# A change to a kernel

A Trainium2 kernel in Tile for eight cores. Each change is traced through the code before it is run; then its result is given, and at the end why.

## The reference

~~~python
import jax, jax.numpy as jnp
from jax import lax
import numpy as np
D_MODEL = 1024
BATCH = 1
SEQ = 1024
DEPTH = 1
GRID_W = 64
N_ATT_HEADS = 8
ATT_HEAD_DIM = 64
D_ATT = N_ATT_HEADS * ATT_HEAD_DIM
WIN_H_MAX = 8
WIN_W = 16
Q_BLOCK_W = 16
KV_BLOCK_W = Q_BLOCK_W + WIN_W
N_COL_BLOCKS = GRID_W // Q_BLOCK_W
D_REC = D_MODEL
N_REC_BLOCKS = 16
REC_BLOCK = D_REC // N_REC_BLOCKS
CONV_W = 4
LRU_C = 8.0
N_DIR = 2
D_FF = 4 * D_MODEL
EPS = 1e-6
D_IN = 3 * D_ATT + 2 * D_REC + 2 * D_MODEL
SPLITS = [int(v) for v in np.cumsum([D_ATT, D_ATT, D_ATT, D_REC, D_REC, D_MODEL])]
kernel_name = "hybrid_natten_rglru_gated_encoder"
def rms_norm(x, g):
    x32 = x.astype(jnp.float32)
    y = x32 * lax.rsqrt(jnp.mean(x32 * x32, axis=-1, keepdims=True) + EPS)
    return (y * g.astype(jnp.float32)).astype(x.dtype)
def neighbourhood_attention(q, k, v, rpb):
    b, s, h, dh = q.shape
    rows = s // GRID_W
    kh = min(WIN_H_MAX, rows)
    r = np.arange(rows)
    row_start = np.clip(r - kh // 2, 0, rows - kh)
    row_idx = row_start[:, None] + np.arange(kh)[None, :]
    n = np.arange(N_COL_BLOCKS)
    col_start = np.clip(n * Q_BLOCK_W - WIN_W // 2, 0, GRID_W - KV_BLOCK_W)
    col_idx = col_start[:, None] + np.arange(KV_BLOCK_W)[None, :]
    qc = n[:, None] * Q_BLOCK_W + np.arange(Q_BLOCK_W)[None, :]
    win_start = np.clip(qc - WIN_W // 2, 0, GRID_W - WIN_W)
    kc = col_idx[:, None, :]
    valid = (kc >= win_start[..., None]) & (kc < win_start[..., None] + WIN_W)
    d_row = row_idx - r[:, None] + (WIN_H_MAX - 1)
    d_col = np.clip(kc - qc[..., None], -(WIN_W - 1), WIN_W - 1) + (WIN_W - 1)
    scale = ATT_HEAD_DIM ** -0.5
    q_blk = (q * scale).reshape(b, rows, N_COL_BLOCKS, Q_BLOCK_W, h, dh).transpose(0, 4, 1, 2, 3, 5)
    k_grid = k.reshape(b, rows, GRID_W, h, dh).transpose(0, 3, 1, 2, 4)
    v_grid = v.reshape(b, rows, GRID_W, h, dh).transpose(0, 3, 1, 2, 4)
    ri = row_idx[:, None, :, None]
    ci = col_idx[None, :, None, :]
    kg = k_grid[:, :, ri, ci]
    vg = v_grid[:, :, ri, ci]
    scores = jnp.einsum('bhrnqd,bhrnikd->bhrnqik', q_blk, kg).astype(jnp.float32)
    bias = rpb.astype(jnp.float32)[:, d_row[:, None, None, :, None], d_col[None, :, :, None, :]]
    scores = scores + bias[None]
    scores = jnp.where(valid[:, :, None, :], scores, -1e30)
    probs = jax.nn.softmax(scores, axis=(-2, -1)).astype(v.dtype)
    out = jnp.einsum('bhrnqik,bhrnikd->bhrnqd', probs, vg)
    return out.transpose(0, 2, 3, 4, 1, 5).reshape(b, s, h * dh)
def centred_depthwise_conv(u, w, bias):
    s = u.shape[1]
    left = CONV_W // 2
    right = CONV_W - 1 - left
    up = jnp.pad(u, ((0, 0), (left, right), (0, 0)))
    out = bias
    for j in range(CONV_W):
        out = out + up[:, j:j + s] * w[j]
    return out
def block_diag_linear(u, w, b):
    bsz, s, c = u.shape
    ub = u.reshape(bsz, s, N_REC_BLOCKS, REC_BLOCK)
    return jnp.einsum('bsnc,ncd->bsnd', ub, w).reshape(bsz, s, c) + b
def rg_lru(u, w_a, b_a, w_i, b_i, lam, reverse):
    r_gate = jax.nn.sigmoid(block_diag_linear(u, w_a, b_a)).astype(jnp.float32)
    i_gate = jax.nn.sigmoid(block_diag_linear(u, w_i, b_i))
    log_a = -LRU_C * r_gate * jax.nn.softplus(-lam.astype(jnp.float32))
    a = jnp.exp(log_a)
    mult = jnp.sqrt(jnp.maximum(-jnp.expm1(2.0 * log_a), 0.0))
    bx = mult * (i_gate * u).astype(jnp.float32)
    def combine(c1, c2):
        a1, b1 = c1
        a2, b2 = c2
        return a1 * a2, a2 * b1 + b2
    _, h = lax.associative_scan(combine, (a, bx), axis=1, reverse=reverse)
    return h.astype(u.dtype)
def setup_float32(seed: int = 0) -> dict:
    key = jax.random.key(0)
    ks = jax.random.split(key, 20)
    f32 = jnp.float32
    nrm = lambda k, shape, fan_in: jax.random.normal(k, shape, f32) * (fan_in ** -0.5)
    x = jax.random.normal(ks[0], (BATCH, SEQ, D_MODEL), f32)
    ln1_g = 1.0 + 0.05 * jax.random.normal(ks[1], (DEPTH, D_MODEL), f32)
    w_in = nrm(ks[2], (DEPTH, D_MODEL, D_IN), D_MODEL)
    b_in = 0.02 * jax.random.normal(ks[3], (DEPTH, D_IN), f32)
    rpb = 0.02 * jax.random.normal(ks[4], (DEPTH, N_ATT_HEADS, 2 * WIN_H_MAX - 1, 2 * WIN_W - 1), f32)
    w_att_o = nrm(ks[5], (DEPTH, D_ATT, D_MODEL), D_ATT)
    conv_w = nrm(ks[6], (DEPTH, CONV_W, D_REC), CONV_W)
    conv_b = 0.02 * jax.random.normal(ks[7], (DEPTH, D_REC), f32)
    w_rg_a = nrm(ks[8], (DEPTH, N_DIR, N_REC_BLOCKS, REC_BLOCK, REC_BLOCK), REC_BLOCK)
    b_rg_a = 0.02 * jax.random.normal(ks[9], (DEPTH, N_DIR, D_REC), f32)
    w_rg_i = nrm(ks[10], (DEPTH, N_DIR, N_REC_BLOCKS, REC_BLOCK, REC_BLOCK), REC_BLOCK)
    b_rg_i = 0.02 * jax.random.normal(ks[11], (DEPTH, N_DIR, D_REC), f32)
    a_c = jax.random.uniform(ks[12], (DEPTH, N_DIR, D_REC), f32, 0.9, 0.999)
    a0 = a_c ** (1.0 / LRU_C)
    lru_lambda = jnp.log(a0) - jnp.log1p(-a0)
    w_rec_o = nrm(ks[13], (DEPTH, D_REC, D_MODEL), D_REC)
    w_out = nrm(ks[14], (DEPTH, D_MODEL, D_MODEL), D_MODEL)
    ln2_g = 1.0 + 0.05 * jax.random.normal(ks[15], (DEPTH, D_MODEL), f32)
    w_ff1 = nrm(ks[16], (DEPTH, D_MODEL, D_FF), D_MODEL)
    w_ff2 = nrm(ks[17], (DEPTH, D_FF, D_MODEL), D_FF)
    lnf_g = 1.0 + 0.05 * jax.random.normal(ks[18], (D_MODEL,), f32)
    return {"x": x, "ln1_g": ln1_g, "w_in": w_in, "b_in": b_in, "rpb": rpb,
            "w_att_o": w_att_o, "conv_w": conv_w, "conv_b": conv_b,
            "w_rg_a": w_rg_a, "b_rg_a": b_rg_a, "w_rg_i": w_rg_i, "b_rg_i": b_rg_i,
            "lru_lambda": lru_lambda, "w_rec_o": w_rec_o, "w_out": w_out,
            "ln2_g": ln2_g, "w_ff1": w_ff1, "w_ff2": w_ff2, "lnf_g": lnf_g}
def reference_float32(x, ln1_g, w_in, b_in, rpb, w_att_o, conv_w, conv_b, w_rg_a, b_rg_a,
              w_rg_i, b_rg_i, lru_lambda, w_rec_o, w_out, ln2_g, w_ff1, w_ff2, lnf_g):
    b, s, _ = x.shape
    for l in range(DEPTH):
        h = rms_norm(x, ln1_g[l])
        z = h @ w_in[l] + b_in[l]
        q, k, v, u, y_branch, g_att, g_rec = jnp.split(z, SPLITS, axis=-1)
        q = q.reshape(b, s, N_ATT_HEADS, ATT_HEAD_DIM)
        k = k.reshape(b, s, N_ATT_HEADS, ATT_HEAD_DIM)
        v = v.reshape(b, s, N_ATT_HEADS, ATT_HEAD_DIM)
        y_att = neighbourhood_attention(q, k, v, rpb[l]) @ w_att_o[l]
        u = centred_depthwise_conv(u, conv_w[l], conv_b[l])
        h_fwd = rg_lru(u, w_rg_a[l, 0], b_rg_a[l, 0], w_rg_i[l, 0], b_rg_i[l, 0], lru_lambda[l, 0], False)
        h_bwd = rg_lru(u, w_rg_a[l, 1], b_rg_a[l, 1], w_rg_i[l, 1], b_rg_i[l, 1], lru_lambda[l, 1], True)
        y_rec = ((h_fwd + h_bwd) * jax.nn.gelu(y_branch)) @ w_rec_o[l]
        mixed = jax.nn.sigmoid(g_att) * y_att + jax.nn.sigmoid(g_rec) * y_rec
        x = x + mixed @ w_out[l]
        h2 = rms_norm(x, ln2_g[l])
        x = x + jnp.square(jax.nn.relu(h2 @ w_ff1[l])) @ w_ff2[l]
    return rms_norm(x, lnf_g)
_drawn_inputs = setup_float32
def setup_float32(seed=0):
    import zlib
    import numpy as np
    out = dict(_drawn_inputs(seed))
    spreads = {}
    factors = {'rpb': 37.053, 'b_rg_a': 34.065, 'b_rg_i': 25.203}
    for name, (base, spread) in spreads.items():
        noise = np.random.default_rng([zlib.crc32(name.encode()), seed]).standard_normal(out[name].shape)
        drawn = base * np.exp(spread * noise) if base else spread * noise
        out[name] = __import__('jax').numpy.asarray(drawn.astype(out[name].dtype))
    for name, factor in factors.items():
        out[name] = (out[name] * factor).astype(out[name].dtype)
    return out
def setup_inputs():
    return {k: jnp.asarray(v).astype(jnp.bfloat16) for k, v in setup_float32(0).items()}
def reference(**inputs):
    out = reference_float32(**{k: v.astype(jnp.float32) for k, v in inputs.items()})
    return jax.tree.map(lambda v: v.astype(jnp.bfloat16), out)
~~~

## The kernel

This version passes the check below. Lines that stand in the diff are not repeated here, as marked.

~~~python
import concourse.bass as bass
from concourse import mybir
from concourse.masks import make_identity
BF = mybir.dt.bfloat16
F32 = mybir.dt.float32
AF = mybir.ActivationFunctionType
OP = mybir.AluOpType
AX = mybir.AxisListType
C8 = ("core_a", "core_b", "hbm")
EPS = 1e-6
NEG = -1e30
def input_shard_spec():
    return {
        "x": (None, C8, None),
        "rpb": (None, C8, None, None),
        "conv_w": (None, None, C8),
        "conv_b": (None, C8),
        "w_rg_a": (None, None, C8, None, None),
        "b_rg_a": (None, None, C8),
        "w_rg_i": (None, None, C8, None, None),
        "b_rg_i": (None, None, C8),
        "lru_lambda": (None, None, C8),
    }
def kernel(tc, ins, outs):
    nc = tc.nc
    G = [list(range(8))]
    V, S, T, P = nc.vector, nc.scalar, nc.tensor, nc.gpsimd
    import contextlib
    es = contextlib.ExitStack()
    with es:
        es.enter_context(tc.manual_schedule())
# ... lines 32 to 43 stand in the diff
                              reason="weight load pacing")
        attR = keep.tile([64, 8, 128], BF, name="attR")
        recR = keep.tile([128, 8, 128], BF, name="recR")
        gaR = keep.tile([128, 8, 128], BF, name="gaR")
        grR = keep.tile([128, 8, 128], BF, name="grR")
        xs = keep.tile([128, 1024], BF, name="xs")
        ident = keep.tile([128, 128], BF, name="ident")
        ident2 = keep.tile([128, 128], BF, name="ident2")
        cols = keep.tile([128, 48], F32, name="cols")
        halfc = keep.tile([128, 48], F32, name="halfc")
        ssq = keep.tile([128, 8], F32, name="ssq")
        epst = keep.tile([128, 1], F32, name="epst")
        quart = keep.tile([128, 1], F32, name="quart")
        bq8 = keep.tile([128, 1], F32, name="bq8")
        sp = keep.tile([128, 4, 2], F32, name="sp")
        n4 = keep.tile([128, 2], F32, name="n4")
        sm = keep.tile([128, 8, 4], F32, name="sm")
        fin = keep.tile([128, 8], F32, name="fin")
        rows1 = p1.tile([8, 128], BF, name="rows1")
        rows = p1.tile([48, 128], BF, name="rows")
        diagr = p1.tile([128, 128], BF, name="diagr")
        junk = p1.tile([128, 1024], BF, name="junk")
        zero = p1.tile([128, 512], BF, name="zero")
        hown = p1.tile([128, 8, 128], BF, name="hown")
        diag = p1.tile([128, 4, 128], BF, name="diag")
        wg = p1.tile([128, 4, 128], BF, name="wg")
        sel = p1.tile([128, 4, 2, 128], BF, name="sel")
        wqk = p1.tile([128, 8, 2, 64], BF, name="wqk")
        wv = p1.tile([128, 8, 64], BF, name="wv")
        vnat = p1.tile([128, 8, 64], BF, name="vnat")
        upad = p1.tile([128, 1028], BF, name="upad")
        bias_ = [p1.tile([128, 1552], BF, name=f"bias{h}") for h in range(2)]
        bias = [b[:, 0:1536].rearrange("p (n k) -> p n k", n=4) for b in bias_]
        qT = p1.tile([64, 1024], BF, name="qT")
        kT = p1.tile([64, 1024], BF, name="kT")
        vsb = p1.tile([128, 4, 4, 64], BF, name="vsb")
        prs = [p1.tile([128, 384], BF, name=f"pr{i}") for i in range(4)]
        pTs = [p1.tile([128, 3, 128], BF, name=f"pT{i}") for i in range(4)]
        attT = p1.tile([64, 1024], BF, name="attT")
        ta = [p1.tile([128, 1024], F32, name=f"ta{d}") for d in range(2)]
        ti = [p1.tile([128, 1024], BF, name=f"ti{d}") for d in range(2)]
        a2 = [p1.tile([128, 1024], F32, name=f"a2{d}") for d in range(2)]
        wu = p1.tile([128, 1024], F32, name="wu")
        uc = p1.tile([128, 1024], BF, name="uc")
        gy = p1.tile([128, 1024], BF, name="gy")
        rec = p1.tile([128, 1024], BF, name="rec")
        wi = [p1.tile([128, 8, 128], BF, name=f"wi{s}") for s in range(4)]
        hT = [p1.tile([128, 8, 256], BF, name=f"hT{j}") for j in range(4)]
        gt = [junk, p1.tile([128, 1024], BF, name="gt1")]
        watt = wm.tile([128, 4, 1024], BF, name="watt", offset=0)
        wrec = wm.tile([128, 8, 1024], BF, name="wrec", offset=8192)
        wout = wm.tile([128, 8, 1024], BF, name="wout", offset=24576)
        w1 = [wp.tile([128, 8, 512], BF, name=f"w1_{m}") for m in range(8)]
        tb = dram.tile([4, 16, 15, 32], BF, name="tb")
        neg = rec[0:64, 0:480]
        V.memset(neg, NEG)
        V.memset(epst[:], EPS)
        V.memset(rows[:], 0.0)
        V.memset(zero[:], 0.0)
# ... lines 103 to 158 stand in the diff
            return bass.AP(tensor=tap.tensor, offset=tap.offset + off, ap=dims)
        def rpap(off, dims):
            return bass.AP(tensor=rp.tensor, offset=rp.offset + off, ap=dims)
        CS, NS = 480, 7680
        for n in (1, 2):
            nc.sync.dma_start(out=tbap(n * NS, [[CS + 1, 16], [32, 15], [1, 16]]),
                              in_=rpap(7, [[0, 16], [31, 15], [1, 16]]))
        nc.sync.dma_start(out=tbap(0, [[32, 15], [CS, 8], [1, 16]]),
                          in_=rpap(15, [[31, 15], [-1, 8], [1, 16]]))
        nc.sync.dma_start(out=tbap(8 * CS, [[CS + 1, 8], [32, 15], [1, 16]]),
                          in_=rpap(7, [[0, 8], [31, 15], [1, 16]]))
        nc.sync.dma_start(out=tbap(3 * NS + 8, [[CS + 1, 8], [32, 15], [1, 16]]),
# ... lines 171 to 176 stand in the diff
                nc.gpsimd.dma_start(
                    out=wg[b * 64:(b + 1) * 64, 2 * gi:2 * gi + 2, b * 64:(b + 1) * 64],
                    in_=ins[nm][0][:, b].rearrange("d c e -> c d e"),
                )
        for h in range(2):
            V.memset(bias_[h][:], NEG)
            for rl in range(8):
# ... lines 184 to 190 stand in the diff
        pst = psum.tile([128, 48], BF, tag="bank", name="pst")
        T.transpose(pst[:], rows[:], ident[0:48, 0:48])
        V.tensor_copy(cols[:, 0:16], pst[:, 0:16])
        V.tensor_copy(cols[:, 24:48], pst[:, 24:48])
        V.tensor_scalar(halfc[:, 0:16], cols[:, 0:16], 0.5, None, OP.mult)
        V.tensor_scalar(bq8[:], cols[:, 0:1], 0.125, None, OP.mult)
        lam = cols[:, 14:16]
        V.tensor_scalar(sp[:, 0], lam, -1.0, 0.0, OP.mult, OP.max)
        V.scalar_tensor_tensor(sp[:, 1], lam, -1.0, lam, OP.mult, OP.min)
        for j in range(4):
            V.tensor_scalar(diag[:, j, :], ident[:], cols[:, 5 + j:6 + j], None, OP.mult)
        S.activation(sp[:, 1], sp[:, 1], AF.Exp)
        S.activation(sp[:, 2], sp[:, 1], AF.Ln, bias=1.0)
        V.tensor_tensor(sp[:, 3], sp[:, 0], sp[:, 2], OP.add)
# ... lines 205 to 211 stand in the diff
            for par in range(2):
                P.tensor_copy(sel[:, n, par, par * 64:(par + 1) * 64].rearrange("p (r c) -> p r c", r=2),
                              ident[:].rearrange("p (r c) -> p r c", r=2)[:, :, c0:c0 + 32])
        P.tensor_scalar(ident2[:], ident[:], 2.0, None, OP.mult)
        for j in range(4):
            cc.wait_inc(cc.sems[j], inc, acquire=[hT[j][:]])
        def zmm(ps, w, j, n, kk):
            return T.matmul(ps[:].rearrange("p (a b) -> p a b", a=4), w,
                            hT[j][:, 4 * n:4 * n + 4, kk * 128:(kk + 1) * 128],
                            start=(j == 0 and kk == 0), stop=(j == 3 and kk == 1))
        Ms = [lambda k: wi[0][:, k, :], lambda k: wqk[:, k].rearrange("p s c -> p (s c)")]
        zps = [[bank(f"z{m}{n}") for n in range(2)] for m in range(2)]
        for j in range(4):
            for m in range(2):
                for n in range(2):
                    for kk in range(2):
                        zmm(zps[m][n], Ms[m](2 * j + kk), j, n, kk)
# ... lines 229 to 236 stand in the diff
            return d
        ld(wv[:], w_qkv[:, :, 2, bass.ds(pid * 64, 64)], gathered)
        for s in range(1, 4):
# ... lines 240 to 251 stand in the diff
            sl = slice(n * 512, (n + 1) * 512)
            S.activation(qT[:, sl].rearrange("p (m r c) -> p r m c", m=4, r=8)[:, ::-1],
                         zps[1][n][0:64, :].rearrange("p (r m c) -> p r m c", r=8, m=4), AF.Identity, bias=bq8[0:64], scale=0.125)
            S.activation(kT[:, sl], zps[1][n][64:128, :], AF.Identity, bias=cols[64:128, 0:1])
        for n in range(2):
            cb = bank(f"cv{n}")
            for j in range(4):
                T.matmul(cb[:], diag[:, j, :], upad[:, n * 512 + j:n * 512 + j + 512], start=(j == 0), stop=(j == 3))
            V.tensor_scalar(uc[:, n * 512:(n + 1) * 512], cb[:], cols[:, 9:10], None, OP.add)
        vb = bank("vb")
        def vproj(r0):
            for R in range(r0, r0 + 4):
                for k in range(8):
                    j, kk = divmod(k, 2)
                    T.matmul(vb[:, R * 64:(R + 1) * 64], hT[j][:, R, kk * 128:(kk + 1) * 128], wv[:, k, :],
                             start=(k == 0), stop=(k == 7))
        cstart = [0, 8, 24, 32]
# ... lines 269 to 287 stand in the diff
                T.transpose(pt_[:, t, :], pr[:, t * 128:(t + 1) * 128], ident[:])
            V.tensor_copy(pTs[i % 4][:], pt_[:])
        def pv(i):
            h, n = divmod(i, 4)
            if n == 0:
                avs[h] = bank(f"av{h}")
            for t in range(3):
                T.matmul(avs[h][0:64, n * 128:(n + 1) * 128], vsb[:, h + t, n, :], pTs[i % 4][:, t, :],
                         start=(t == 0), stop=(t == 2))
        def attout(h):
            V.tensor_scalar(
                attT[:, h * 512:(h + 1) * 512].rearrange("p (r n c) -> p n r c", r=8, n=4)[:, :, ::-1],
                avs[h][0:64, :].rearrange("p (n r c) -> p n r c", n=4, r=8), cols[0:64, 32:33], None, OP.add)
        def gates(d):
            for dst, gi in ((ta[d], 0), (ti[d], 1)):
                for n in range(2):
                    sl = slice(n * 512, (n + 1) * 512)
# ... lines 305 to 333 stand in the diff
                n = 2 * n2 + nn
                for par in range(2):
                    T.matmul(vk[:, nn * 256:(nn + 1) * 256].rearrange("p (g d) -> p g d", g=4), sel[:, n, par, :],
                             vnat[:].rearrange("p (g t) d -> p g t d", t=2)[:, :, par, :],
# ... lines 338 to 393 stand in the diff
        w2 = [p2.tile([128, 4, 1024], BF, name=f"w2_{g}") for g in range(8)]
        lnf = p2.tile([128, 1024], BF, name="lnf")
        attK = p2.tile([128, 4, 128], BF, name="attK")
        mix = p2.tile([128, 8, 128], BF, name="mix")
        t1 = [p2.tile([128, 256], F32, name=f"t1{g}") for g in range(4)]
        t2 = [p2.tile([128, 256], F32, name=f"t2{g}") for g in range(2)]
        x2 = p2.tile([128, 1024], F32, name="x2")
        x2b = p2.tile([128, 1024], BF, name="x2b")
        x2T = p2.tile([128, 8, 128], BF, name="x2T")
        junk2 = p2.tile([128, 512], BF, name="junk2")
        act = wm.tile([128, 32, 128], BF, name="act", offset=0)
# ... lines 405 to 424 stand in the diff
        for g in range(4):
            yr = bank(f"yr{g}")
            for m in (2 * g, 2 * g + 1):
# ... lines 428 to 435 stand in the diff
                for k in ks:
                    T.matmul(po[n][:], mix[:, k, :], wout[:, k, n * 512:(n + 1) * 512], start=False, stop=(k == 7))
# ... lines 438 to 444 stand in the diff
                            cols[:, 24 + 2 * q:26 + 2 * q].unsqueeze(2).broadcast_to([128, 2, 128]), OP.mult)
        for n in range(2):
            sl = slice(n * 512, (n + 1) * 512)
            V.tensor_scalar(x2[:, sl], po[n][:], 0.5, None, OP.mult)
            S.activation(junk2[:], x2[:, sl], AF.Square, accum_out=ssq[:, 3 + n:4 + n])
        V.tensor_tensor(ssq[:, 3:4], ssq[:, 3:4], ssq[:, 4:5], OP.add)
        V.tensor_scalar(ssq[:, 3:4], ssq[:, 3:4], 1.0 / 1024, EPS, OP.mult, OP.add)
        V.reciprocal(ssq[:, 5:6], ssq[:, 3:4])
        for mg in range(8):
            fb = bank(f"f{mg}")
            for mi in range(4):
                for k in range(8):
                    T.matmul(fb[:, mi * 128:(mi + 1) * 128], w1[mg][:, k, mi * 128:(mi + 1) * 128], x2T[:, k, :],
                             start=(k == 0), stop=(k == 7))
            rl_ = rls[mg % 2]
            S.activation(rl_[:], fb[:], AF.Relu)
            V.tensor_tensor(act[:, 4 * mg:4 * mg + 4].rearrange("p a b -> p (a b)"), rl_[:], rl_[:], OP.mult)
        S.activation(fin[:, 3:4], epst[:], AF.Sqrt)
        y = wm.tile([128, 1024], F32, name="y", offset=8192)
        yl = wm.tile([128, 1024], F32, name="yl", offset=12288)
        ob = wm.tile([128, 1024], BF, name="ob", offset=16384)
        allo = wm.tile([128, 8, 1024], BF, name="allo", offset=18432)
        pf = [bank(f"pf{n}") for n in range(2)]
        def ff2(n, k):
            T.matmul(pf[n][:], act[:, k, :], w2[k // 4][:, k % 4, n * 512:(n + 1) * 512], start=(k == 0), stop=(k == 31))
        for k in range(24):
            for n in range(2):
                ff2(n, k)
        for n in range(2):
            sl = slice(n * 512, (n + 1) * 512)
            for k in range(24, 32):
                ff2(n, k)
            V.scalar_tensor_tensor(y[:, sl], pf[n][:], ssq[:, 5:6], x2[:, sl], OP.mult, OP.add)
            S.activation(junk2[:], y[:, sl], AF.Square, accum_out=ssq[:, 6 + n:7 + n])
            (P if n == 0 else V).tensor_tensor(yl[:, sl], y[:, sl], lnf[:, sl], OP.mult)
        V.tensor_tensor(fin[:, 0:1], ssq[:, 6:7], ssq[:, 7:8], OP.add)
        S.activation(fin[:, 1:2], fin[:, 0:1], AF.Sqrt, scale=1.0 / 1024, bias=epst[:])
        V.reciprocal(fin[:, 2:3], fin[:, 1:2])
        S.activation(ob[:, 0:512], yl[:, 0:512], AF.Copy, scale=fin[:, 2:3])
        V.tensor_scalar(ob[:, 512:1024], yl[:, 512:1024], fin[:, 2:3], None, OP.mult)
        with tc.collective(replica_groups=G, shared_outs=[allo[:]], sems=1) as c2:
            inc = c2.remote_dma_broadcast_einops(allo[:], ob[:], remote_sem=c2.sems[0], repeat="R p f -> S p R f")
            c2.wait_inc(c2.sems[0], inc, acquire=[allo[:]])
        nc.sync.dma_start(out=outs[0][0].rearrange("(k p) c -> p k c", p=128), in_=allo[:])
~~~

## The check

Each version is built for the chip and then run in the instruction-level simulator with its race detector on. The run must end, and the outputs must be finite and agree with the reference within bounds. A version can fail by a data race, a semaphore race, a deadlock, NaN or inf, wrong values, a read of memory that it has not written, or a refusal by the build. The simulator fills memory that was never written with NaN and refuses most reads of bytes that still belong to an earlier tile. Tile gives a tile its slot at its first write; tiles of one tag take their slots in the order in which the code first writes them, while other ready work may be reordered; a deadlock over slots is found when the kernel is built.

## Change 1, to the kernel above

~~~diff
--- before.py
+++ after.py
@@ -32,12 +32,14 @@
         wp = es.enter_context(tc.sbuf_pool(name="wp", bufs=1))
         wm = es.enter_context(tc.sbuf_pool(name="wm", bufs=1))
         keep = es.enter_context(tc.sbuf_pool(name="keep", bufs=1))
-        psum = es.enter_context(tc.psum_pool(name="psum", bufs=8))
+        psum = es.enter_context(tc.psum_pool(name="psum", bufs=5))
         dram = es.enter_context(tc.tile_pool(name="dram", bufs=1, space=bass.MemoryType.DRAM))
         ph1 = tc.sbuf_pool(name="ph1", bufs=1)
         p1 = ph1.__enter__()
         def bank(name):
             return psum.tile([128, 512], F32, tag="bank", name=name)
+        def scbank(name):
+            return psum.tile([128, 512], F32, tag="sc", bufs=3, name=name)
         def after(inst, other):
             tc.add_manual_dep(inst.ins, other.ins.name,
                               mybir.DependencyInfo(mybir.DependencyClass.Sync, mybir.DependencyReason.DATA),
@@ -103,56 +105,29 @@
         V.memset(quart[:], 0.25)
         V.memset(upad[:, 0:2], 0.0)
         V.memset(upad[:, 1026:1028], 0.0)
+        nc.scalar.dma_start(out=xs[:], in_=ins["x"][0])
+        pid = nc.sync.partition_id()
         make_identity(nc, ident[:])
         S.activation(fin[:, 0:1], epst[:], AF.Sqrt)
-        nc.sync.dma_start(out=xs[:], in_=ins["x"][0])
-        nc.sync.dma_start(out=rows1[:], in_=ins["ln1_g"][0].rearrange("(a c) -> a c", c=128))
-        nc.sync.dma_start(out=rows[14:16, :], in_=ins["lru_lambda"][0])
-        nc.sync.dma_start(out=rows[12:14, :], in_=ins["b_rg_i"][0])
-        nc.sync.dma_start(out=tb[:].rearrange("n c d k -> (n c) (d k)"), in_=neg)
-        pid = nc.sync.partition_id()
         w_in = ins["w_in"][0].rearrange("(k p) c -> p k c", p=128)
         w_big = w_in[:, :, 1536:5632].rearrange("p k (s c) -> p k s c", s=4)
         w_qkv = w_in[:, :, 0:1536].rearrange("p k (s c) -> p k s c", s=3)
         b_in = ins["b_in"]
         bqkv = b_in[:, 0:1536].rearrange("o (s c) -> o s c", s=3)
         nc.sync.dma_start(out=wi[0][:], in_=w_big[:, :, 0, bass.ds(pid * 128, 128)])
+        nc.gpsimd.dma_start(out=tb[:].rearrange("n c d k -> (n c) (d k)"), in_=neg)
+        nc.gpsimd.dma_start(out=rows1[:], in_=ins["ln1_g"][0].rearrange("(a c) -> a c", c=128))
         for s in range(2):
             nc.sync.dma_start(out=wqk[:, :, s, :], in_=w_qkv[:, :, s, bass.ds(pid * 64, 64)])
-        nc.sync.dma_start(out=rows[1:5, :], in_=b_in[0, 1536:5632].rearrange("(s c) -> s c", s=4)[:, bass.ds(pid * 128, 128)])
-        nc.sync.dma_start(out=rows[0:1, :].rearrange("o (s c) -> o s c", s=2), in_=bqkv[:, 0:2, bass.ds(pid * 64, 64)])
-        nc.sync.dma_start(out=rows[32:33, 0:64], in_=bqkv[:, 2, bass.ds(pid * 64, 64)])
+        nc.gpsimd.dma_start(out=rows[14:16, :], in_=ins["lru_lambda"][0])
         nc.gpsimd.dma_start(out=rows[24:32, :], in_=ins["ln2_g"][0].rearrange("(a c) -> a c", c=128))
         nc.gpsimd.dma_start(out=rows[5:9, :], in_=ins["conv_w"][0])
         nc.gpsimd.dma_start(out=rows[9:10, :], in_=ins["conv_b"][:])
         nc.gpsimd.dma_start(out=rows[10:12, :], in_=ins["b_rg_a"][0])
-        wb = bank("warm")
-        for _ in range(9):
-            T.matmul(wb[:], zero[:, 0:128], zero[:], start=True, stop=True)
-        S.activation(junk[:, 0:512], xs[:, 0:512], AF.Square, accum_out=ssq[:, 0:1])
-        V.scalar_tensor_tensor(hown[:, 4:8, :].rearrange("p a b -> p (a b)"), xs[:, 512:1024], 1.0, xs[:, 512:1024],
-                               OP.mult, OP.mult, accum_out=ssq[:, 7:8])
-        V.tensor_tensor(ssq[:, 0:1], ssq[:, 0:1], ssq[:, 7:8], OP.add)
-        S.activation(ssq[:, 1:2], ssq[:, 0:1], AF.Sqrt, scale=1.0 / 1024, bias=epst[:])
-        pst1 = psum.tile([128, 8], BF, tag="bank", name="pst1")
-        T.transpose(pst1[:], rows1[:], ident[0:8, 0:8])
-        V.tensor_copy(cols[:, 16:24], pst1[:])
-        V.reciprocal(ssq[:, 2:3], ssq[:, 1:2])
-        V.tensor_scalar(diagr[:], ident[:], ssq[:, 2:3], None, OP.mult)
-        ccm = tc.collective(
-            replica_groups=G, sems=8,
-            shared_outs=[t[:] for t in hT] + [attR[:], recR[:], gaR[:], grR[:]])
-        cc = ccm.__enter__()
-        for j in range(4):
-            ph = psum.tile([128, 2, 128], F32, tag="bank", name=f"ph{j}")
-            for kk in range(2):
-                T.matmul(ph[:, kk, :], xs[:, (2 * j + kk) * 128:(2 * j + kk + 1) * 128], diagr[:], start=True, stop=True)
-            V.tensor_tensor(hown[:, 2 * j:2 * j + 2, :], ph[:],
-                            cols[:, 16 + 2 * j:18 + 2 * j].unsqueeze(2).broadcast_to([128, 2, 128]), OP.mult)
-            inc = cc.remote_dma_broadcast_einops(
-                hT[j][:], hown[:, 2 * j:2 * j + 2, :].rearrange("p k f -> p (k f)"),
-                remote_sem=cc.sems[j], repeat="R p f -> S p R f")
-        gathered = cc.last_trigger
+        nc.gpsimd.dma_start(out=rows[12:14, :], in_=ins["b_rg_i"][0])
+        nc.sync.dma_start(out=rows[1:5, :], in_=b_in[0, 1536:5632].rearrange("(s c) -> s c", s=4)[:, bass.ds(pid * 128, 128)])
+        nc.sync.dma_start(out=rows[0:1, :].rearrange("o (s c) -> o s c", s=2), in_=bqkv[:, 0:2, bass.ds(pid * 64, 64)])
+        nc.sync.dma_start(out=rows[32:33, 0:64], in_=bqkv[:, 2, bass.ds(pid * 64, 64)])
         tap = tb[:]
         rp = ins["rpb"][0, 0]
         def tbap(off, dims):
@@ -171,6 +146,33 @@
                           in_=rpap(7, [[0, 8], [31, 15], [1, 16]]))
         nc.sync.dma_start(out=tbap(8 * CS + 3 * NS + 16, [[32, 15], [CS, 8], [1, 16]]),
                           in_=rpap(7, [[31, 15], [-1, 8], [1, 16]]))
+        wb = bank("warm")
+        for _ in range(5):
+            T.matmul(wb[:], zero[:, 0:128], zero[:], start=True, stop=True)
+        S.activation(junk[:, 0:512], xs[:, 0:512], AF.Square, accum_out=ssq[:, 0:1])
+        V.scalar_tensor_tensor(hown[:, 4:8, :].rearrange("p a b -> p (a b)"), xs[:, 512:1024], 1.0, xs[:, 512:1024],
+                               OP.mult, OP.mult, accum_out=ssq[:, 7:8])
+        V.tensor_tensor(ssq[:, 0:1], ssq[:, 0:1], ssq[:, 7:8], OP.add)
+        S.activation(ssq[:, 1:2], ssq[:, 0:1], AF.Sqrt, scale=1.0 / 1024, bias=epst[:])
+        pst1 = psum.tile([128, 8], BF, tag="bank", name="pst1")
+        T.transpose(pst1[:], rows1[:], ident[0:8, 0:8])
+        V.reciprocal(ssq[:, 2:3], ssq[:, 1:2])
+        V.tensor_scalar(diagr[:], ident[:], ssq[:, 2:3], None, OP.mult)
+        V.tensor_copy(cols[:, 16:24], pst1[:])
+        ccm = tc.collective(
+            replica_groups=G, sems=8,
+            shared_outs=[t[:] for t in hT] + [attR[:], recR[:], gaR[:], grR[:]])
+        cc = ccm.__enter__()
+        for j in range(4):
+            ph = psum.tile([128, 2, 128], F32, tag="bank", name=f"ph{j}")
+            for kk in range(2):
+                T.matmul(ph[:, kk, :], xs[:, (2 * j + kk) * 128:(2 * j + kk + 1) * 128], diagr[:], start=True, stop=True)
+            V.tensor_tensor(hown[:, 2 * j:2 * j + 2, :], ph[:],
+                            cols[:, 16 + 2 * j:18 + 2 * j].unsqueeze(2).broadcast_to([128, 2, 128]), OP.mult)
+            inc = cc.remote_dma_broadcast_einops(
+                hT[j][:], hown[:, 2 * j:2 * j + 2, :].rearrange("p k f -> p (k f)"),
+                remote_sem=cc.sems[j], repeat="R p f -> S p R f")
+        gathered = cc.last_trigger
         P.memset(wg[:], 0.0)
         for b in range(2):
             for gi, nm in enumerate(("w_rg_a", "w_rg_i")):
@@ -184,7 +186,7 @@
                 R = 8 * h + rl
                 rs = min(max(R - 4, 0), 8)
                 k0, d0 = rs - 4 * h, rs - R + 7
-                (nc.sync if h == 0 else nc.gpsimd).dma_start(
+                nc.sync.dma_start(
                     out=bias[h][(7 - rl) * 16:(8 - rl) * 16, :, k0 * 32:(k0 + 8) * 32],
                     in_=tap[:, :, d0:d0 + 8, :].rearrange("n c d k -> c n (d k)"),
                 )
@@ -205,7 +207,7 @@
         V.tensor_scalar(n4[:], sp[:, 3], -4.0, None, OP.mult)
         S.activation(fin[:, 1:2], epst[:], AF.Tanh)
         wb2 = bank("warm2")
-        for _ in range(6):
+        for _ in range(8):
             T.matmul(wb2[:], zero[:, 0:128], zero[:], start=True, stop=True)
         P.memset(sel[:], 0.0)
         for n, c0 in enumerate((0, 8, 24, 32)):
@@ -229,8 +231,8 @@
         stream = []
         def ld(out, in_, extra=None):
             d = nc.sync.dma_start(out=out, in_=in_)
-            if len(stream) >= 3:
-                after(d, stream[-3])
+            if len(stream) >= 4:
+                after(d, stream[-4])
             if extra is not None:
                 after(d, extra)
             stream.append(d)
@@ -240,12 +242,12 @@
             ld(wi[s][:], w_big[:, :, s, bass.ds(pid * 128, 128)])
         for t, nm, kt in ((watt, "w_att_o", 4), (wrec, "w_rec_o", 8), (wout, "w_out", 8)):
             v = ins[nm][0].rearrange("(k p) c -> p k c", p=128)
-            for k in range(0, kt, 2):
-                ld(t[:, k:k + 2], v[:, k:k + 2])
+            for k in range(kt):
+                ld(t[:, k], v[:, k])
         v1 = ins["w_ff1"][0].rearrange("(k p) c -> p k c", p=128)
         for m in range(8):
-            for kh in range(2):
-                ld(w1[m][:, 4 * kh:4 * kh + 4], v1[:, 4 * kh:4 * kh + 4, m * 512:(m + 1) * 512])
+            for kq in range(4):
+                ld(w1[m][:, 2 * kq:2 * kq + 2], v1[:, 2 * kq:2 * kq + 2, m * 512:(m + 1) * 512])
         for n in range(2):
             V.tensor_scalar(upad[:, 2 + n * 512:2 + (n + 1) * 512], zps[0][n][:], cols[:, 1:2], None, OP.add)
         for n in range(2):
@@ -269,19 +271,20 @@
         sc = {}
         def scores(i):
             h, n = divmod(i, 4)
-            sc[i] = bank(f"sc{i}")
+            sc[i] = scbank(f"sc{i}")
             c0 = cstart[n]
             T.matmul(sc[i][:, 0:384], ident[:], bias[h][:, n, :], start=True, stop=False)
             kv = kT[:].rearrange("p (r c) -> p r c", c=64)[:, 4 * h:4 * h + 12, c0:c0 + 32]
             T.matmul(sc[i][:, 0:384].rearrange("p (a b) -> p a b", b=32), qT[:, i * 128:(i + 1) * 128], kv, start=False, stop=True)
             V.tensor_reduce(sm[:, i, 0:1], sc[i][:, 0:384], AX.X, OP.max, negate=True)
-        def softm(i):
-            pr = prs[i % 4]
-            S.activation(pr[:], sc[i][:, 0:384], AF.Exp, bias=sm[:, i, 0:1], accum_out=sm[:, i, 1:2])
+        def expo(i):
+            S.activation(prs[i % 4][:], sc[i][:, 0:384], AF.Exp, bias=sm[:, i, 0:1], accum_out=sm[:, i, 1:2])
+        def norm(i):
             V.reciprocal(sm[:, i, 2:3], sm[:, i, 1:2])
-            P.tensor_scalar(pr[:], pr[:], sm[:, i, 2:3], None, OP.mult)
+            V.tensor_scalar(prs[i % 4][:], prs[i % 4][:], sm[:, i, 2:3], None, OP.mult)
         avs = {}
         def pt(i):
+            norm(i)
             pr = prs[i % 4]
             pt_ = psum.tile([128, 3, 128], BF, tag="bank", name=f"ptp{i}")
             for t in range(3):
@@ -305,29 +308,36 @@
                     gp = bank(f"g{gi}{d}{n}")
                     T.matmul(gp[:], wg[:, 2 * gi + d, :], uc[:, sl], start=True, stop=True)
                     S.activation(dst[:, sl], gp[:], AF.Tanh, bias=halfc[:, 10 + 2 * gi + d:11 + 2 * gi + d], scale=0.5)
-            V.scalar_tensor_tensor(ti[d][:], ti[d][:], 1.0, uc[:], OP.add, OP.mult)
+            P.tensor_tensor(wu[:], ti[d][:], uc[:], OP.mult)
+            P.tensor_tensor(ti[d][:], wu[:], uc[:], OP.add)
         def zhalf(w, n, name):
             ps = bank(name)
             for k in range(8):
                 zmm(ps, w[:, k, :], k // 2, n, k % 2)
             return ps
-        def decay(d):
-            S.activation(ta[d][:], ta[d][:], AF.Exp, bias=n4[:, d:d + 1], scale=n4[:, d:d + 1])
-            P.tensor_scalar(ta[d][:], ta[d][:], 1.0, None, OP.min)
         def zy(n):
             V.tensor_scalar(gy[:, n * 512:(n + 1) * 512], zhalf(wi[1], n, f"zy{n}")[:], cols[:, 2:3], None, OP.add)
+        def square(d):
+            V.tensor_scalar(ta[d][:], ta[d][:], 1.0, None, OP.min)
+            V.tensor_tensor(a2[d][:], ta[d][:], ta[d][:], OP.mult)
+        scores(0)
+        expo(0)
+        scores(1)
+        gates(0)
+        expo(1)
         vproj(0)
-        gates(0)
+        gates(1)
+        scores(2)
+        for d in range(2):
+            S.activation(ta[d][:], ta[d][:], AF.Exp, bias=n4[:, d:d + 1], scale=n4[:, d:d + 1])
+        scores(3)
         vproj(4)
-        gates(1)
-        S.copy(vnat[:].rearrange("p r d -> p (r d)"), vb[:])
-        scores(0)
-        scores(1)
-        decay(0)
-        decay(1)
+        V.tensor_copy(vnat[:].rearrange("p r d -> p (r d)"), vb[:])
+        expo(2)
+        expo(3)
+        square(0)
+        square(1)
         zy(0)
-        scores(2)
-        scores(3)
         for n2 in range(2):
             vk = bank(f"vk{n2}")
             for nn in range(2):
@@ -338,56 +348,61 @@
                              start=(par == 0), stop=(par == 1))
             V.tensor_copy(vsb[:, :, 2 * n2:2 * n2 + 2, :].rearrange("p g n d -> p n g d"),
                           vk[:].rearrange("p (n g d) -> p n g d", n=2, g=4))
-        for i in range(4):
-            softm(i)
-            if i < 2:
-                V.tensor_tensor(a2[i][:], ta[i][:], ta[i][:], OP.mult)
+        for d in range(2):
+            S.activation(a2[d][:], a2[d][:], AF.Sqrt, bias=quart[:], scale=-0.25)
         zy(1)
+        scores(4)
+        hdir = [rec, ti[1]]
+        def recur(d):
+            V.tensor_tensor(wu[:], ti[d][:], a2[d][:], OP.mult)
+            if d == 0:
+                V.tensor_tensor_scan(hdir[d][:], ta[d][:], wu[:], 0.0, OP.mult, OP.add)
+            else:
+                V.tensor_tensor_scan(hdir[d][:, ::-1], ta[d][:, ::-1], wu[:, ::-1], 0.0, OP.mult, OP.add)
+        gps = [zhalf(wi[2], 0, "zga0"), zhalf(wi[2], 1, "zga1")]
+        for n in range(2):
+            S.activation(gt[0][:, n * 512:(n + 1) * 512], gps[n][:], AF.Tanh, bias=halfc[:, 3:4], scale=0.5)
+        for n in range(2):
+            S.activation(gy[:, n * 512:(n + 1) * 512], gy[:, n * 512:(n + 1) * 512], AF.Gelu_apprx_tanh)
+        recur(0)
+        scores(5)
+        scores(6)
         pt(0)
         for i in range(4):
-            scores(4 + i)
             if i < 3:
                 pt(i + 1)
             pv(i)
-            softm(4 + i)
         attout(0)
-        for d in range(2):
-            S.activation(a2[d][:], a2[d][:], AF.Sqrt, bias=quart[:], scale=-0.25)
-        for n in range(2):
-            S.activation(gy[:, n * 512:(n + 1) * 512], gy[:, n * 512:(n + 1) * 512], AF.Gelu_apprx_tanh)
-        gps = [zhalf(wi[2], 0, "zga0")]
+        expo(4)
+        expo(5)
+        recur(1)
+        gps = [zhalf(wi[3], 0, "zgr0")]
+        scores(7)
+        gps.append(zhalf(wi[3], 1, "zgr1"))
+        for n in range(2):
+            S.activation(gt[1][:, n * 512:(n + 1) * 512], gps[n][:], AF.Tanh, bias=halfc[:, 4:5], scale=0.5)
+        expo(6)
+        expo(7)
+        V.tensor_tensor(rec[:], rec[:], ti[1][:], OP.add)
+        V.tensor_tensor(rec[:], rec[:], gy[:], OP.mult)
         pt(4)
         for i in range(4, 8):
             if i < 7:
                 pt(i + 1)
             pv(i)
         attout(1)
-        gps.append(zhalf(wi[2], 1, "zga1"))
-        hdir = [rec, ti[1]]
-        for d in range(2):
-            V.tensor_tensor(wu[:], ti[d][:], a2[d][:], OP.mult)
-            if d == 0:
-                V.tensor_tensor_scan(hdir[d][:], ta[d][:], wu[:], 0.0, OP.mult, OP.add)
-            else:
-                V.tensor_tensor_scan(hdir[d][:, ::-1], ta[d][:, ::-1], wu[:, ::-1], 0.0, OP.mult, OP.add)
-        V.tensor_tensor(rec[:], rec[:], ti[1][:], OP.add)
-        V.tensor_tensor(rec[:], rec[:], gy[:], OP.mult)
         def a2a(dst, src, sem):
             return cc.remote_dma_broadcast_einops(
                 dst[:], src[:].rearrange("p (s f) -> p s f", s=8), remote_sem=cc.sems[sem],
                 rearrange="R p S f -> S p R f")
-        i5 = a2a(attR, attT, 5)
-        for n in range(2):
-            S.activation(gt[0][:, n * 512:(n + 1) * 512], gps[n][:], AF.Tanh, bias=halfc[:, 3:4], scale=0.5)
         i6 = a2a(gaR, gt[0], 6)
-        cc.wait_inc(cc.sems[5], i5, acquire=[attR[:]])
-        cc.wait_inc(cc.sems[6], i6, acquire=[gaR[:]])
-        for n in range(2):
-            S.activation(gt[1][:, n * 512:(n + 1) * 512], zhalf(wi[3], n, f"zgr{n}")[:], AF.Tanh, bias=halfc[:, 4:5], scale=0.5)
         i4 = a2a(recR, rec, 4)
         i7 = a2a(grR, gt[1], 7)
+        i5 = a2a(attR, attT, 5)
         cc.wait_inc(cc.sems[4], i4, acquire=[recR[:]])
+        cc.wait_inc(cc.sems[6], i6, acquire=[gaR[:]])
         cc.wait_inc(cc.sems[7], i7, acquire=[grR[:]])
+        cc.wait_inc(cc.sems[5], i5, acquire=[attR[:]])
         ccm.__exit__(None, None, None)
         ph1.__exit__(None, None, None)
         p2 = es.enter_context(tc.sbuf_pool(name="p2", bufs=1, reuse_waits="tile"))
@@ -405,20 +420,10 @@
         rls = [p2.tile([128, 512], BF, name=f"rl{i}") for i in range(2)]
         v2 = ins["w_ff2"][0].rearrange("(k p) c -> p k c", p=128)
         for g in range(8):
-            for kh in range(2):
-                ld(w2[g][:, 2 * kh:2 * kh + 2], v2[:, 4 * g + 2 * kh:4 * g + 2 * kh + 2])
+            for k in range(4):
+                ld(w2[g][:, k], v2[:, 4 * g + k])
         ld(lnf[:], ins["lnf_g"][:].unsqueeze(0).broadcast_to([128, 1024]))
         ar = attR[:].rearrange("p (a b) f -> p a b f", b=2)
-        V.tensor_copy(attK[0:64], ar[:, :, 0, :])
-        V.tensor_copy(attK[64:128], ar[:, :, 1, :])
-        yab = [bank(f"ya{h}") for h in range(2)]
-        for m in range(8):
-            for k in range(4):
-                T.matmul(yab[m // 4][:, (m % 4) * 128:(m % 4 + 1) * 128], watt[:, k, m * 128:(m + 1) * 128], attK[:, k, :],
-                         start=(k == 0), stop=(k == 3))
-        for g in range(4):
-            V.scalar_tensor_tensor(t1[g][:], gaR[:, 2 * g:2 * g + 2].rearrange("p a b -> p (a b)"), 1.0,
-                                   yab[g // 2][:, (g % 2) * 256:(g % 2 + 1) * 256], OP.add, OP.mult)
         po = [bank(f"po{n}") for n in range(2)]
         for n in range(2):
             T.matmul(po[n][:], ident2[:], xs[:, n * 512:(n + 1) * 512], start=True, stop=False)
@@ -428,8 +433,19 @@
                 for k in range(8):
                     T.matmul(yr[:, (m % 2) * 128:(m % 2 + 1) * 128], wrec[:, k, m * 128:(m + 1) * 128], recR[:, k, :],
                              start=(k == 0), stop=(k == 7))
-            V.scalar_tensor_tensor(t2[g % 2][:], grR[:, 2 * g:2 * g + 2].rearrange("p a b -> p (a b)"), 1.0,
+            V.scalar_tensor_tensor(t1[g][:], grR[:, 2 * g:2 * g + 2].rearrange("p a b -> p (a b)"), 1.0,
                                    yr[:, 0:256], OP.add, OP.mult)
+            if g == 1:
+                V.tensor_copy(attK[0:64], ar[:, :, 0, :])
+                V.tensor_copy(attK[64:128], ar[:, :, 1, :])
+        for g in range(4):
+            ya = scbank(f"ya{g}")
+            for m in (2 * g, 2 * g + 1):
+                for k in range(4):
+                    T.matmul(ya[:, (m % 2) * 128:(m % 2 + 1) * 128], watt[:, k, m * 128:(m + 1) * 128], attK[:, k, :],
+                             start=(k == 0), stop=(k == 3))
+            V.scalar_tensor_tensor(t2[g % 2][:], gaR[:, 2 * g:2 * g + 2].rearrange("p a b -> p (a b)"), 1.0,
+                                   ya[:, 0:256], OP.add, OP.mult)
             V.tensor_tensor(mix[:, 2 * g:2 * g + 2].rearrange("p a b -> p (a b)"), t1[g][:], t2[g % 2][:], OP.add)
         for ks in (range(0, 6), range(6, 8)):
             for n in range(2):
@@ -438,7 +454,7 @@
         for q in range(4):
             n = q // 2
             S.activation(x2b[:, q * 256:(q + 1) * 256], po[n][:, (q % 2) * 256:(q % 2 + 1) * 256], AF.Copy, scale=0.5)
-            px = psum.tile([128, 2, 128], BF, tag="bank", name=f"px{q}")
+            px = psum.tile([128, 2, 128], BF, tag="sc", bufs=3, name=f"px{q}")
             for t in range(2):
                 T.transpose(px[:, t, :], x2b[:, (2 * q + t) * 128:(2 * q + t + 1) * 128], ident[:])
             V.tensor_tensor(x2T[:, 2 * q:2 * q + 2, :], px[:],
~~~

### Trace

1. The diff, in order.
   - PSUM pool `bufs` 8 to 5, plus a new `scbank` with tag `"sc"`, `bufs=3`.
   - `xs` load goes to the scalar queue; `tb` fill, `rows1` and some `rows` loads go to gpsimd; `pid` is read earlier.
   - Warm matmuls 9 to 5; the norm and hT broadcast block moves below the `tb` overlay DMAs.
   - Bias loads all on sync; `warm2` 6 to 8; `ld` pacing depth 3 to 4; weight loads cut finer.
   - Scores use `sc`; `softm` splits into `expo` and `norm`, the latter on Vector.
   - `gates` uses `wu` on gpsimd; `decay` becomes a written-out Exp plus `square`; the middle is reordered.
   - The four all-to-alls are sent together, then waited on.
   - The tail does yr before ya; ya and px use `sc`.

2. PSUM space: each tile is at most 512 fp32, one 2 KiB bank. 5 + 3 = 8 banks, exactly the 8 the Trainium skill's PSUM page gives. It fits.

3. Slots of `"bank"`, by first write. Does any tile need a slot whose release stands later in the code?
   - `pst1`, `ph0..3` and `pst` are each consumed in turn; `warm` and `warm2` are only written, never read.
   - `zps` holds 4 tiles together, within 5; `upad`, `qT` and `kT` consume them before `cv0`.
   - `vb` is created early but first written in `vproj(0)`, after `gates(0)`. It stays live over the four `gp` tiles of `gates(1)`, each freed by its own tanh: 2 needed at least.
   - `zga0/1`: 2 live. `ptp1`, `av0`: 2 live. `zgr0/1` come after `attout(0)`.
   - `po0/1` stay live over `yr0..3`, each freed by its multiply: 3 needed. `f` tiles and `pf0/1` follow.
   The maximum is 4.

4. Would a strict rotation give `yr3` the slot of `po0`, which is released only after `mix`? The passing code settles how slots are chosen: there `vb` was written first, then eight gate tiles with 8 slots, and the eighth gate tanh stood before `S.copy(vnat...)`. Strict rotation would have hung that version. So slots come from whichever are free, and `yr3` takes one of the three released by earlier `yr` tiles.

5. Slots of `"sc"`: sc0 and sc1 live; `expo(0)` and `expo(1)` precede `scores(2)`. sc2 and sc3 live; `expo(2)`, `expo(3)` precede `scores(4)`. Then sc4, sc5, sc6 are live together: 3 of 3. `scores(7)` follows `expo(4)` and `expo(5)`, so a slot is free. `ya0..3` each end in a multiply; `px0..3` each in the `x2T` write. Every release precedes the demand.

6. Can engine order close a cycle across queues? `scores(7)` on PE needs `expo(4)` on Scalar; that sits behind the zga tanhs and the gelus, whose producers were written earlier. `expo(4)` rewrites `prs[0]`, last read by `pt(0)`; `expo(5..7)` rewrite buffers read by `pt(1..3)`, all above. All dependencies point backward in the written order.

7. Attention data: `pt(i)` calls `norm(i)` first, which takes `sm[:, i, 1:2]` from `expo(i)`'s accumulator and scales `prs[i % 4]` in place. For i=0, 3 and 7 the `expo` precedes. `pv(0)` needs `vsb[:, 0:3, 0]`, written by the `vk` loop above. The in-place `tensor_scalar` covers exactly its input. `vb` groups finish each R column range before the next starts, so a later `start=True` clears only bits of finished sums.

8. Gates arithmetic: `wu = ti*uc`, then `ti = wu + uc` equals the old `(ti+1)*uc`. Both operands are SBUF, legal for GpSimd. `wu` is rewritten by `gates(1)` and by `recur` on Vector; Tile tracks those hazards. The GpSimd page warns that its cores do not synchronise between consecutive instructions, but both ops use the same partitions per core, and Tile adds semaphores.

9. Recurrence: Exp on `ta`, then `square` clamps to 1 and squares, then Sqrt with bias `quart`, scale -0.25: argument non-negative, no NaN. `recur(0)` writes `rec`, `recur(1)` writes `ti[1]` after reading it into `wu`; the sum and the `gy` multiply follow both and the gelus. `gt[0]` (`junk`) is written after the early square output is dead.

10. Startup DMAs: the `tb` fill is now on gpsimd and the overlays on sync. Are these unordered writes to DRAM? The DMA page says even a shared queue would not order two DMAs, so the old version already relied on Tile's dependency on `tb`'s handle; `tbap` keeps `tensor=tap.tensor`. The h==1 bias reads formerly crossed queues the same way. All rows 0:1, 1:5, 5:16, 24:32, 32:33 are still loaded after `V.memset(rows...)`. `xs` precedes the squares, `rows1` the transpose, and `pid` its first use.

11. Bias on sync: each load waits on `V.memset(bias_[h])`, which lies behind the hown multiplies; these need `xs` (scalar) and `rows1` (gpsimd), neither behind sync's later work. No cycle.

12. Loads: `watt` has k=0..3, `wrec` and `wout` 0..7; `w1` kq=0..3 covers 0..8; `w2` k=0..3 reads `v2` rows up to 31. Complete. `stream[-4]` is guarded by `len >= 4`.

13. Collectives: sems 4, 5, 6, 7 each have one send and one wait with its own increment, and each acquire names the matching buffer. Sources `gt[0]`, `rec`, `gt[1]`, `attT` are complete before sending. Readers `attK`, `recR`, `grR`, `gaR` come after all four waits. Where the old code waited on 5 and 6 early, nothing between read those buffers.

14. Tail: `t1[g]` now carries the rec product, `t2[g % 2]` the attention one; the sum `mix` is the same. `attK` is written at g==1, before ya. `act` over `watt` waits for the ya reads.

15. Forecast: no fault survives. The riskiest access is sc6, which fills the last of three `sc` slots; it is closed by `expo(4)` standing before `scores(7)`. The cross-queue `tb` fill is the next, closed by the shared handle. The version should pass.

Verdict before the run: it passes the check (chance of passing: 85 in 100).

### Result

The version passed the check.

## Why change 1 passed

A near version gave wrong values:

~~~text
AssertionError: relative error 5.988858e-02 > 2e-2
assert 0.05988858113565332 < 0.02
~~~

From that version to this one:

~~~diff
--- before.py
+++ after.py
@@ -368,5 +368,4 @@
         scores(5)
         scores(6)
-        expo(4)
         pt(0)
         for i in range(4):
@@ -375,4 +374,5 @@
             pv(i)
         attout(0)
+        expo(4)
         expo(5)
         recur(1)
~~~

The riskiest place is the reuse of four softmax buffers by eight tiles. `expo(i)` writes `prs[i % 4]`, so `expo(4)` overwrites what `expo(0)` left in `prs[0]`. The change moves normalisation into `pt(i)`: `norm(i)` scales that buffer in place, then the transposes read it. The old contents are therefore needed until `pt(0)` is written. In the passing version `expo(4)` stands after `attout(0)`, so `pt(0)` has already been written.

The near version differs only in putting `expo(4)` before `pt(0)`. Tile orders accesses by the code as written, so no race arises; the program itself is wrong. `pt(0)` would take tile 4's exponentials scaled by the reciprocal of tile 0's sum, and `norm(4)` would later scale the same buffer a second time. Both tiles come out finite but wrong, which fits "relative error 5.988858e-02 > 2e-2". The message names no buffer, but these are the only lines that differ.

The rule comes from the code: the index `i % 4` and the in-place scaling. PSUM also holds: 5 plus 3 banks make the 8 the Trainium skill's PSUM page gives, and `expo(4)` and `expo(5)` precede `scores(7)`. The pass is a simulator result; a run on the chip is not run.

The trace in hindsight. The forecast was right. Step 6 decided it: "`expo(4)` rewrites `prs[0]`, last read by `pt(0)`", with `expo(5..7)` likewise after `pt(1..3)`. Step 15 ranked the `sc` slots above this reuse, yet the near version keeps `expo(4)` before `scores(7)` and still fails, so the `prs` order is what mattered. Step 4 inferred slot choice from the earlier kernel; the build's success agrees with it. The result settles the doubts over slots, at the build, and over the `tb` fill moved to gpsimd, in the simulator only.

To carry over. When a softmax is split so that normalisation happens later and in place, check for each rotating buffer that the write for tile i + 4 stands after the last read of tile i in the written order.
